# A change to a kernel

A Trainium2 kernel in raw Bass. Each change is traced through the code before it is run; then its result is given, and at the end why.

## The inputs

From the reference program:

~~~python
D_MODEL = 1024
BATCH = 1
SEQ = 512
DEPTH = 1
CHUNK = 64
MIX_WIDTH = D_MODEL
CONV_W = MIX_WIDTH // 2
LRU_W = MIX_WIDTH - CONV_W
N_CONV_HEADS = 8
N_LRU_HEADS = 8
CONV_HD = CONV_W // N_CONV_HEADS
LRU_HD = LRU_W // N_LRU_HEADS
SHORT_CONV_K = 3
LRU_CONV_K = 4
LRU_C = 8.0
N_IN = 3 * CONV_W + 2 * LRU_W
PEER_HEADS = 8
PEER_TOPK = 16
N_KEYS = 128
N_EXPERTS = N_KEYS * N_KEYS
PEER_DK = 128
PEER_DK_HALF = PEER_DK // 2
PEER_BLOCK = 128
EPS = 1e-6
MIX_WIDTH_2 = D_MODEL
MOBA_WIDTH = MIX_WIDTH_2 // 2
MOBA_HEAD_DIM = 64
MOBA_HEADS = MOBA_WIDTH // MOBA_HEAD_DIM
MOBA_BLOCK = 256
MOBA_TOPK = 3
QUERY_CHUNK = 128
GDN_WIDTH = MIX_WIDTH_2 - MOBA_WIDTH
GDN_HEAD_DIM = 128
GDN_HEADS = GDN_WIDTH // GDN_HEAD_DIM
GDN_CONV = 4
GDN_CHUNK = 64
IN_SPLITS = (MOBA_WIDTH,) * 4 + (GDN_WIDTH,) * 4 + (GDN_HEADS, GDN_HEADS)
IN_WIDTH = sum(IN_SPLITS)
RMS_EPS = 1e-6
NEG_INF = -1e30
_drawn_inputs = setup_inputs
def setup_inputs(seed=0):
    out = dict(first_inputs(seed))
    for name, value in second_inputs(seed + 1).items():
        if name != "x":
            out[name + "_2"] = value
    return out
def setup_inputs(seed=0):
    import zlib
    import numpy as np
    out = dict(_drawn_inputs(seed))
    spreads = {}
    factors = {'norm1_g': 3.989, 'b_r': 8.0, 'b_i': 8.0, 'gn_a': 7.615, 'gn_b': 7.588, 'norm2_g': 5.241}
    for name, (base, spread) in spreads.items():
        noise = np.random.default_rng([zlib.crc32(name.encode()), seed]).standard_normal(out[name].shape)
        drawn = base * np.exp(spread * noise) if base else spread * noise
        out[name] = __import__('jax').numpy.asarray(drawn.astype(out[name].dtype))
    for name, factor in factors.items():
        out[name] = (out[name] * factor).astype(out[name].dtype)
    return out
~~~

## The kernel

This version passes the check below. Parts that the changes do not touch are left out, as marked.

~~~python
from contextlib import ExitStack
import concourse.bass as bass
from concourse import mybir
P = 128
D = 1024
KC = D // P
T = 512
TB = T // P
F32 = mybir.dt.float32
F32R = mybir.dt.float32r
U32 = mybir.dt.uint32
ALU = mybir.AluOpType
# ... lines 13 to 15 left out
HEADS = 8
TOPK = 16
N_KEYS = 128
LOWEST = -3.0e38
RAW = 4
SPLIT = 2
U_IN = 0
U_OUT = U_IN + 20
U_Q = U_OUT + 8
U_EU = U_Q + 8
U_EV = U_EU + N_KEYS
U_IN2 = U_EV + N_KEYS
U_OUT2 = U_IN2 + 32
U_END = U_OUT2 + 8
QUAD = 4
WT = 32
# ... lines 32 to 37 stand in the diff
                  ("cbb", 4), ("br", 4), ("bi", 4), ("lam", 4), ("gdn", 1),
                  ("caw", 12), ("cbw", 16), ("c2w", 48), ("bada", 48), ("c", 8), ("alog", 4), ("dtb", 4)):
# ... lines 40 to 87 left out
        for what, tb in (("M", 0), ("M", 1), ("X", 0), ("M", 2), ("X", 1), ("M", 3), ("X", 2), ("X", 3)):
# ... lines 89 to 112 left out
    while len([st for st in steps if st[0] == "pv"]) < MH * TB:
# ... lines 114 to 165 left out
        self.eng, self.sem, self.n, self.at = eng, sem, 0, None
    def post(self, ins):
        ins.then_inc(self.sem, 1)
        self.n += 1
        return self.n
    def wait(self):
        self.eng.wait_ge(self.sem, self.n if self.at is None else self.at + self.n)
    def link(self, ins):
        self.post(ins)
        self.wait()
def build(nc, A, out):
    with ExitStack() as ctx:
        def sb(name, shape, dt=F32):
            return ctx.enter_context(nc.sbuf_tensor(name, shape, dt))
        def sem(name):
            return ctx.enter_context(nc.semaphore(name))
        PS = ctx.enter_context(nc.psum_tensor("PS", [P, 8, 512], F32))
        xres = sb("xres", [P, KC, T])
        act_hi = sb("act_hi", [P, KC, T], F32R)
        act_lo = sb("act_lo", [P, KC, T], F32R)
        raw = sb("raw", [P, RAW, D])
        w_hi = sb("w_hi", [P, SPLIT, D], F32R)
        w_lo = sb("w_lo", [P, SPLIT, D], F32R)
        ident = sb("ident", [P, P])
        ones = sb("ones", [P, P])
        upper = sb("upper", [P, P])
        iota = sb("iota", [P, P])
# ... lines 193 to 198 left out
        def region(name, start, *shape, dt=None):
            n = 1
            for s in shape:
                n *= s
            assert start + n <= ARENA, (name, start + n)
            used[name] = (start, start + n)
            ap = arena[:, start:start + n]
            if dt is not None:
                ap = ap.bitcast(dt)
            if len(shape) == 2:
                ap = ap.rearrange("p (a b) -> p a b", a=shape[0])
            if len(shape) == 3:
                ap = ap.rearrange("p (a b c) -> p a b c", a=shape[0], b=shape[1])
            return ap
# ... lines 213 to 244 left out
        halves = region("halves", 29848, 1, P)[:, 0, :]
# ... lines 246 to 256 stand in the diff
        topv = region("topv", 18688, 16, TOPK)
        topi = region("topi", 18944, 16, TOPK, dt=U32)
        topf = region("topf", 19200, 16, TOPK)
        bestv = region("bestv", 23312, TB * HEADS, TOPK)
        bestp = region("bestp", 19584, HEADS, TOPK, dt=U32)
        pick = region("pick", 19712, 2, 128, dt=U32)
# ... lines 263 to 272 stand in the diff
        IT = region("IT", 8192, TB, 512)
        Dm = region("Dm", 10240, TB, 512)
        DTm = region("DTm", 12288, TB, 512)
# ... lines 276 to 291 left out
        L = region("L", 22528, 3, 512)
# ... lines 293 to 318 left out
        def h4(ap):
# ... lines 320 to 327 stand in the diff
        ada_used = sem("ada_used")
# ... lines 329 to 331 left out
        raw_in = [sem(f"raw_in{i}") for i in range(RAW)]
        pool_made = sem("pool_made")
        pool_chain = sem("pool_chain")
        hi_split = sem("hi_split")
        lo_split = sem("lo_split")
        unit_done = sem("unit_done")
# ... lines 338 to 348 left out
        dve_chain = sem("dve_chain")
# ... lines 350 to 366 left out
        score_sb = sem("score_sb")
        ex_in = sem("ex_in")
        ex_out = sem("ex_out")
        routed_ready = sem("routed_ready")
        route_ps = sem("route_ps")
        route_sb = sem("route_sb")
        gelu_done = sem("gelu_done")
        gel_st = [sem("gel_st0"), sem("gel_st1")]
        hot_ready = sem("hot_ready")
        gate_ps = sem("gate_ps")
        gate_sb = sem("gate_sb")
        gate_st = [sem("gate_st0"), sem("gate_st1")]
# ... lines 379 to 384 stand in the diff
        bank_full = [sem(f"bank_full{b}") for b in range(2, 6)]
# ... lines 386 to 456 left out
        def full(ins, *name):
            ins.then_inc(bank_full[JOBS[name] % 4], 1)
        def freed(ins, *name):
            ins.then_inc(bank_free[JOBS[name] % 4], 1)
        block = ctx.enter_context(nc.Block())
        NQ = N_KEYS // QUAD
# ... lines 463 to 466 left out
        Y_SCALE = (13, 16, 17, 18, 19, 20, 20, 20)
# ... lines 468 to 475 stand in the diff
            if u < 8:
                return "gr", u - 4
            return ("xa", "gc", "gb")[(u - 8) % 3], (u - 8) // 3
        @block.sync
# ... lines 480 to 486 stand in the diff
                    if i >= 4:
                        sp_.wait_ge(ada_used, i - 3)
                    sp_.dma_start(ada_w[:, i % 4, :], A["w_ada"][h][:, 2048 * (i % 2):2048 * (i % 2) + 2048]
                                  ).then_inc(ada_in[i % 4], 16)
            sp_.dma_start(cols[:, :], A["cols"]).then_inc(consts_in, 16)
            ada_half(0)
            sp_.dma_start(xres[:, :, :], A["x"].rearrange("(c p) t -> p c t", p=P)).then_inc(x_in, 16)
            ada_half(1)
            sp_.dma_start(ba_w, A["w_ba"]).then_inc(ba_in, 16)
# ... lines 496 to 521 left out
            def quad(i, b):
                sp_.dma_start(gate_q[:, b, :], gates_d[i].rearrange("a p c n -> (a p) (c n)") if not isinstance(i, int)
                              else gates_d[i].rearrange("p c n -> p (c n)")).then_inc(gq_in[b], 16)
                sp_.dma_start(gel_q[:, b, :], gel_d[i].rearrange("a p c n -> (a p) (c n)") if not isinstance(i, int)
                              else gel_d[i].rearrange("p c n -> p (c n)")).then_inc(eq_in[b], 16)
            def expert_u(first, r):
                for k in range(RAW):
                    sp_.wait_ge(lo_split, r * RAW + (U_EU + first + k - RAW + 1))
                    sp_.dma_start(raw[:, k, :], A["expert_u"][bass.ds(r * RAW + (first + k), 1)].rearrange(
                        "a p n -> (a p) n")).then_inc(raw_in[k], 16)
            ahead = N2 + 8
# ... lines 533 to 539 stand in the diff
            with sp_.Fori(0, (N_KEYS - ahead) // RAW) as r:
                expert_u(ahead, r)
            for k in range(RAW):
                unit(U_EV + k, A["expert_v"][k])
            for b in range(2):
                sp_.wait_ge(gel_st[b], 16 * (N_KEYS // 4))
# ... lines 546 to 552 stand in the diff
                    quad(bass.ds(r * 2 + (b + 2), 1), b)
            for k in range(QUAD):
                unit(U_EV + N_KEYS - QUAD + k, A["expert_v"][N_KEYS - QUAD + k])
            for w in range(32):
                unit(U_IN2 + w, A["w_in2"][w])
            for w in range(8):
                if w == 2:
                    sp_.wait_ge(pv_done, MH * TB)
                    sp_.wait_ge(wu_ready, TB)
# ... lines 562 to 567 left out
        def _(pool):
# ... lines 569 to 593 left out
            def lower(u, k, r=None):
                at = (lambda v: v) if r is None else (lambda v: r + v)
                pool.wait_ge(hi_split, at(u + 1))
                pool.tensor_tensor(w_lo[:, k % SPLIT, :], raw[:, k % RAW, :], w_hi[:, k % SPLIT, :].bitcast(F32),
                                   ALU.subtract).then_inc(lo_split, 1)
# ... lines 599 to 616 left out
            for n in range(LEVELS):
# ... lines 618 to 621 left out
                                              pattern=[[-2 * b, P // (2 * b)], [0, b]], channel_multiplier=1))
# ... lines 623 to 631 stand in the diff
                pool.wait_ge(sq_ready, 24 + i + 1)
                if i > 1:
                    pool.wait_ge(sq_added, i - 1)
                pool.tensor_tensor(xsq, sq[:, 0, :] if i == 1 else xsq, sq[:, i % 2, :], ALU.add).then_inc(sq_added, 1)
            for st in STEPS2:
# ... lines 637 to 645 left out
                if kind == "mask":
                    if n == 0 and tb == 0:
                        pool.wait_ge(at_ready, TB)
# ... lines 649 to 651 left out
                    pool.tensor_tensor(h4(AO[:, tb % 2, :]), h4(AT[:, tb, :]),
# ... lines 653 to 665 stand in the diff
                mm.then_inc(unit_done, 1)
            def squares(first, count, index, mat):
                for c in range(count):
                    square_sum(first, c, count, index, mat)
            def square_sum(first, c, count, index, mat):
                if index >= 2 and c == 0:
                    pe.wait_ge(rms_ready, index - 1)
                pe.wait_ge(sq_ready, first + c + 1)
                mm = pe.matmul(PS[:, 6 + index % 2, :], mat[:, :], sq[:, (first + c) % 2, :],
# ... lines 675 to 679 left out
            def ada_half(h):
                pe.wait_ge(ada_acc, h + 1)
                for n in range(4):
                    mm = pe.matmul(PS[:, 5, 4 * h + n:4 * h + n + 1], acc[:, h % 2, n * P:(n + 1) * P], ones[:, 0:1],
# ... lines 684 to 736 left out
            for c in range(8):
# ... lines 738 to 741 left out
                linear(U_Q + c, U_Q + c, (U_Q + c) % 3, split=16 if c == 0 else None)
                if U_Q + c in ADA_AFTER:
                    ada_half(ADA_AFTER[U_Q + c])
# ... lines 745 to 764 stand in the diff
                    pe.wait_ge(gate_sb, at(g - 3))
                pe.wait_ge(hot_ready, at(g + 1))
                for t in range(GROUP):
                    s = (GROUP * k + t) % ONEHOT
                    mm = pe.matmul(PS[:, 2 + k % 4, t * P:(t + 1) * P], hot_i[:, s, :], hot_j[:, s, :],
                                   start=True, stop=True)
                mm.then_inc(gate_ps, 1)
# ... lines 772 to 786 stand in the diff
                        for n in range(3):
                            mm = pe.transpose(PS[:, 2, n * P:(n + 1) * P], routed_sb[tb][:, n, :], ident[:, :])
                        mm.then_inc(route_ps, 1)
# ... lines 790 to 794 left out
            with pe.Fori(0, (N2 - N1) // 8 - 1) as r:
                for k in range(8):
                    both(8 + k, r * 8, r * 16)
# ... lines 798 to 822 stand in the diff
                wait_free(pe, *name)
                for h in range(GH):
                    mm = pe.matmul(PS[:, b, h * P:(h + 1) * P], lhs(h), rhs(h), start=True, stop=True)
                full(mm, *name)
            def both_sums(i, c):
# ... lines 828 to 830 left out
                mm = pe.matmul(PS[:, 7, :], fin2[:, c, :], sq[:, i % 2, :], start=(i == 0), stop=(i == KC - 1))
                mm.then_inc(sq_used, 1)
# ... lines 833 to 838 left out
            def turned(name, src, n=4):
                b = bank(*name)
                wait_free(pe, *name)
                for h in range(n):
                    mm = pe.transpose(PS[:, b, h * P:(h + 1) * P], src(h), ident[:, :])
# ... lines 844 to 973 left out
        def _(act):
            chain = Chain(act, act_chain)
            def upper_part(u, k, r=None):
                at = (lambda v: v) if r is None else (lambda v: r + v)
                if r is None:
                    act.wait_ge(raw_in[k % RAW], 16 * (u // RAW + 1))
                else:
                    act.wait_ge(raw_in[k % RAW], r * (16 // RAW) + 16 * (u // RAW + 1))
                if r is not None or u >= SPLIT:
                    act.wait_ge(unit_done, at(u - SPLIT + 1))
                act.activation(w_hi[:, k % SPLIT, :], raw[:, k % RAW, :], ACT.Copy).then_inc(hi_split, 1)
# ... lines 985 to 1071 left out
            for c in range(8):
                act.wait_ge(unit_done, U_Q + c + 1)
                upper_part(U_Q + c + SPLIT, U_Q + c + SPLIT)
                act.activation(qT[:, c, :], PS[:, (U_Q + c) % 3, :], ACT.Copy).then_inc(q_sb, 1)
            for n in range(TB * 4):
# ... lines 1077 to 1082 stand in the diff
                upper_part(U_EU + u + SPLIT, k + SPLIT, r)
                b = (k // 2) % 2
                if not first and k % 2 == 0:
                    if r is None:
# ... lines 1087 to 1100 stand in the diff
                    store_gel(u, u, 0)
            with act.Fori(0, N1 // QUAD - 1) as r:
                for k in range(4):
                    expert_act(4 + k, k, r * 4)
                    if k % 2:
# ... lines 1106 to 1112 stand in the diff
            def gate_copy(g, k, b, r=None):
                at = (lambda v: v) if r is None else (lambda v: r + v)
                act.wait_ge(gate_ps, at(g + 1))
                t0 = (GROUP * k) % WT
                act.activation(stage_w[:, b, :].rearrange("p (j t) -> p j t", t=WT)[:, :, t0:t0 + GROUP],
                               PS[:, 2 + k % 4, :].rearrange("p (t j) -> p j t", t=GROUP), ACT.Copy).then_inc(gate_sb, 1)
            def eight(r=None):
                for k in range(8):
# ... lines 1121 to 1128 left out
                    if r is not None and k % 4 == 0:
                        act.wait_ge(gate_st[b], r * 16 + 16)
                    for g in (2 * k, 2 * k + 1):
                        gate_copy(g + (0 if r is None else 16), g, b, rg)
                    if k % 4 == 3:
                        n = 8 * (b + 1) + (0 if r is None else 16)
                        act.wait_ge(gate_sb, n if r is None else r * 16 + n)
                        if r is None:
                            dst = gates_d[:, :, b, :].rearrange("q p n -> p q n")
                        else:
# ... lines 1139 to 1145 stand in the diff
            with act.Fori(0, (N_KEYS - N2) // QUAD) as r:
                for k in range(QUAD):
# ... lines 1148 to 1156 stand in the diff
            for i, c in enumerate(X_ORDER):
                act.wait_ge(x_ready, 8 + i + 1)
                act.activation(act_hi[:, c, :], xres[:, c, :], ACT.Copy, scale=fgain[:, c:c + 1]).then_inc(ahi_ready, 1)
# ... lines 1160 to 1167 left out
            for st in STEPS2:
# ... lines 1169 to 1217 left out
                if kind == "tokens":
                    wait_full(act, "kt", tb)
                    act.wait_ge(tok_dve, tb + 1)
                    for h in range(GH):
                        ins = act.activation(cv[:, 4 + h, t], PS[:, bank("kt", tb), h * P:(h + 1) * P], ACT.Copy,
                                             scale=egcum[:, 32 + 4 * tb + h:33 + 4 * tb + h])
# ... lines 1224 to 1227 left out
                if kind == "solve":
# ... lines 1229 to 1231 left out
                    act.activation(AT[:, tb, :], PS[:, bank("u", tb), :], ACT.Copy).then_inc(wu_ready, 1)
                    act.wait_ge(wu_ready, tb + 1)
                    freed(act.nop(), "u", tb)
                if kind == "scan":
                    wait_full(act, "o", tb)
                    act.activation(otok[:, :, t], h4(PS[:, bank("o", tb), :]), ACT.Copy).then_inc(o_ready, 1)
                    act.wait_ge(o_ready, tb + 1)
                    freed(act.nop(), "o", tb)
# ... lines 1240 to 1246 stand in the diff
                if kind == "gsquare":
                    if n == 0:
                        act.wait_ge(bank_full[JOBS[("o", 0)] % 4], JOBS[("o", 0)] // 4 + 1)
                    for h in range(GH):
                        if n:
                            act.wait_ge(gsq_ready, 4 * (n - 1) + h + 1)
                        act.activation(gscratch[:, h, :], otok[:, h, t], ACT.Square,
                                       accum_out=gsum[:, 4 * n + h:4 * n + h + 1]).then_inc(gsq_ready, 1)
                if kind == "groot":
                    own = slice(0, 12) if n == 0 else slice(12, 16)
                    act.wait_ge(gsq_ready, own.stop)
                    act.activation(grms[:, own], gsum[:, own], ACT.Sqrt, bias=eps, scale=1.0 / P).then_inc(g_root, 1)
                if kind == "logits":
                    act.wait_ge(nm_ready, n + 1)
                    w = (n % 4 + 1) * P
                    act.activation(L[:, n % 3, 0:w], L[:, n % 3, 0:w], ACT.Exp, bias=nmax[:, n:n + 1],
                                   accum_out=psum_[:, n:n + 1]).then_inc(e_ready, 1)
# ... lines 1264 to 1278 left out
        def _(dve):
# ... lines 1280 to 1438 left out
            def add_square(c):
                dve.wait_ge(sq_ready, 16 + c + 1)
                if c:
                    dve.wait_ge(sq_used, 16 + c)
                    ins = v.tensor_tensor(rms[:, 0, :], rms[:, 0, :], sq[:, c % 2, :], ALU.add)
                else:
                    dve.wait_ge(rinv_ready, 9)
                    ins = v.tensor_copy(rms[:, 0, :], sq[:, 0, :])
                ins.then_inc(sq_used, 1)
            for c in range(8):
# ... lines 1449 to 1455 left out
                dve.wait_ge(unit_done, U_OUT + c + 1)
                v.scalar_tensor_tensor(out=xres[:, c, :], in0=PS[:, (U_OUT + c) % 3, :], scalar=ada[:, 16 + c:17 + c],
                                       in1=xres[:, c, :], op0=ALU.mult, op1=ALU.add).then_inc(x_ready, 1)
# ... lines 1459 to 1463 left out
            for h in (10, 11):
# ... lines 1465 to 1480 stand in the diff
                        chain.link(v.max(topv[:, n, 0:8], s))
# ... lines 1482 to 1511 left out
                v.tensor_tensor(bv, bv, zt.unsqueeze(2).to_broadcast([P, HEADS, TOPK]), ALU.subtract).then_inc(ex_in, 1)
                chain.link(v.tensor_copy(pickf[:, :, :], pick[:, :, :]))
                tf = topf[:, :, :].rearrange("p (h c) k -> p h c k", c=2)
                for c in range(2):
                    e3 = eq.rearrange("p (n a) -> p n a", a=16)
                    chain.link(v.tensor_tensor(e3, pickf[:, c, :].unsqueeze(2).to_broadcast([P, 128, 16]),
                                               iota16.unsqueeze(1).to_broadcast([P, 128, 16]), ALU.is_equal))
                    for h in range(HEADS):
                        eh = eq[:, 256 * h:256 * h + 256].rearrange("p (n a) -> p n a", a=16)
# ... lines 1521 to 1576 stand in the diff
                chain.post(v.tensor_scalar(fin2[:, c, :], ones[:, :], fsq[:, c:c + 1], None, ALU.mult))
            chain.wait()
            dve.nop().then_inc(fg_ready, 1)
            dve.wait_ge(fg_ready, 1)
            dve.wait_ge(unit_done, U_IN2)
# ... lines 1582 to 1587 stand in the diff
                    c = X_ORDER[i - 1]
                    dve.wait_ge(x_ready, 8 + i)
                    dve.wait_ge(ahi_ready, 24 + i)
                    v.scalar_tensor_tensor(out=act_lo[:, c, :], in0=xres[:, c, :], scalar=fgain[:, c:c + 1],
                                           in1=act_hi[:, c, :].bitcast(F32), op0=ALU.mult,
                                           op1=ALU.subtract).then_inc(alo_ready, 1)
# ... lines 1594 to 1614 left out
            for st in STEPS2:
# ... lines 1616 to 1737 left out
                if kind == "X":
# ... lines 1739 to 1745 left out
                    if n < LEVELS - 1:
                        freed(dve.nop(), "x", n, tb)
                    freed(dve.nop(), "xt", n, tb)
# ... lines 1749 to 1755 stand in the diff
                    per_head(VB[:, tb % 2, :], ("vt", tb), beta, 4 * tb)
                    chain.wait()
                    freed(dve.nop(), "kt", tb)
                    freed(dve.nop(), "vt", tb)
                    dve.nop().then_inc(tok_dve, 1)
                if kind == "read" and tb:
                    wait_full(dve, "ws", tb)
                    v.tensor_tensor(M1[:, tb % 2, :], AT[:, tb, :], PS[:, bank("ws", tb), :], ALU.subtract).then_inc(vn_ready, 1)
# ... lines 1764 to 1842 left out
def units(w, order=None):
# ... lines 1844 to 1847 left out
def kernel(**inputs):
# ... lines 1849 to 1854 left out
    e = {
# ... lines 1856 to 1861 left out
        "w_i": a["w_i"][0],
# ... lines 1863 to 1868 stand in the diff
    e["w_out2"] = units(a["w_out_2"][0])
    e["w_ba"] = w2[:, 4096:].reshape(KC, P, 8).transpose(1, 0, 2).reshape(P, 64)
    vectors = dict(n1=a["norm1_g"], n2=a["norm2_g"], fin=a["final_g"], pre2=a["norm_pre_w_2"], post2=a["norm_post_w_2"],
                   gn=_np.concatenate([a["gn_a"], a["gn_b"]], axis=-1), cbb=a["conv_b_b"], br=a["b_r"], bi=a["b_i"],
# ... lines 1873 to 1884 left out
~~~

## The check

Each version is built for the chip and then run in the instruction-level simulator with its race detector on. The run must end, and the outputs must be finite and agree with the reference within bounds. A version can fail by a data race, a semaphore race, a deadlock, NaN or inf, wrong values, a read of memory that it has not written, or a refusal by the build. The simulator fills memory that was never written with NaN and refuses most reads of bytes that still belong to an earlier tile. The race detector takes semaphore waits and drains, with what follows from them, as order. Queue order serves between TensorE's matmuls and transposes, except in the row-tile case below; on another engine it does not order a compute instruction's write after an earlier compute instruction's read, whatever the distance. It also counts as data races, when nothing orders them, two engines on one PSUM bank and 32-partition quadrant, reads included; two matmuls from different row tiles of one tiling mode into one bank and quadrant; and two Pool instructions in which different Q7 cores both read or both write the same 16 partitions, the cores being counted from each operand's start partition. A wait on an engine's compute instruction covers its earlier compute instructions. Most reads of SBUF or PSUM bytes last written under another tensor's name are refused, padding included.

## Change 1, to the kernel above

~~~diff
--- before.py
+++ after.py
@@ -32,6 +32,11 @@
 GROUP = 4
 ONEHOT = 16
 TOK_PER_UNIT = 8
+TD = 384
+GT = TD // P
+TB_ORDER = (3, 0, 1, 2)
+RING = 6
+SLOTS = 128
 COLS = {}
 _n = 0
 for _name, _k in (("n1", 8), ("n2", 8), ("fin", 8), ("pre2", 8), ("post2", 8), ("gn", 8),
@@ -246,11 +251,16 @@
         ba_w = region("ba_w", 29976, 1, 64)[:, 0, :]
         S = region("S", 0, TB * HEADS * 2, N_KEYS)
         stage_w = region("stage_w", 0, 2, N_KEYS * WT)
+        htok = region("htok", 24600, 1, D)[:, 0, :]
+        hsum = region("hsum", 25624, KC, P)
+        vacc = region("vacc", 25624, 1, D)[:, 0, :]
+        rows = [region(f"rows{i}", at, 1, D)[:, 0, :] for i, at in
+                enumerate((26648, 29592, 16384, 17408, 14336, 15360))]
         qT = region("qT", 8192, HEADS, T)
         hot_i = region("hot_i", 8192, ONEHOT, P)
         hot_j = region("hot_j", 8192 + ONEHOT * P, ONEHOT, P)
         keys = region("keys", 12288, HEADS, 256)
-        gel = region("gel", 12288, 2, 1024)
+        gel = region("gel", 12288, 2, 2 * TD)
         cand = region("cand", 14336, HEADS, 256)
         eq = region("eq", 16384, 2048, 1)[:, :, 0]
         rep = region("rep", 18432, 1, 256)[:, 0, :]
@@ -263,10 +273,14 @@
         pickf = region("pickf", 19968, 2, 128)
         zs = region("zs", 23824, 2, TB * HEADS)
         routed_sb = [region(f"routed{i}", 20240 + 384 * i, 3, 128) for i in range(TB)]
-        routeT = region("routeT", 21776, 3, T)
-        gate_q = region("gate_q", 0, 2, 2048)
-        gel_q = region("gel_q", 4096, 2, 2048)
-        craw = region("craw", 14336, 2, 512)
+        routeT = region("routeT", 21776, 3, TD)
+        row_f = region("row_f", 22928, 1, 128)[:, 0, :]
+        row_i = region("row_i", 23056, 1, 128, dt=U32)[:, 0, :]
+        dots = region("dots", 23888, 1, SLOTS)[:, 0, :]
+        dgel = region("dgel", 24016, 1, SLOTS)[:, 0, :]
+        gate_q = region("gate_q", 0, 2, QUAD * TD)
+        gel_q = region("gel_q", 3072, 2, QUAD * TD)
+        craw = region("craw", 8192, 2, TD)
         cv = region("cv", 0, 12, T)
         th2 = region("th2", 6144, 2, T)
         AT = region("AT", 6144, TB, 512)
@@ -320,8 +334,8 @@
             return ap.rearrange("p (h n) -> p h n", h=GH)
         def dram(name, shape):
             return nc.dram_tensor(name, shape, F32).ap()
-        gates_d = dram("gates_d", [N_KEYS // QUAD, P, T // WT, QUAD * WT])
-        gel_d = dram("gel_d", [N_KEYS // QUAD, P, QUAD, T])
+        gates_d = dram("gates_d", [N_KEYS // QUAD, P, TD // WT, QUAD * WT])
+        gel_d = dram("gel_d", [N_KEYS // QUAD, P, QUAD, TD])
         consts_in = sem("consts_in")
         x_in = sem("x_in")
         ada_in = [sem(f"ada_in{i}") for i in range(4)]
@@ -379,6 +393,18 @@
         gq_in = [sem("gq_in0"), sem("gq_in1")]
         eq_in = [sem("eq_in0"), sem("eq_in1")]
         craw_ready = sem("craw_ready")
+        hsum_ready = sem("hsum_ready")
+        htok_ps = sem("htok_ps")
+        htok_ready = sem("htok_ready")
+        rows_known = sem("rows_known")
+        rows_got = [sem(f"rows_got{i}") for i in range(RING)]
+        rows_used = sem("rows_used")
+        dots_gelu = sem("dots_gelu")
+        dots_ready = sem("dots_ready")
+        coef_ready = sem("coef_ready")
+        vacc_ready = sem("vacc_ready")
+        tail_done = sem("tail_done")
+        dve_lo = sem("dve_lo")
         chi_ready = sem("chi_ready")
         clo_ready = sem("clo_ready")
         done_out = sem("done_out")
@@ -468,8 +494,31 @@
         GATE_BANKS = ((3, 4), (6, 7))
         X_ORDER = (6, 7, 0, 1, 2, 3, 4, 5)
         GATES = 5
-        N1 = 48
-        N2 = N1 + T // TOK_PER_UNIT
+        N1 = 64
+        N2 = N1 + TD // TOK_PER_UNIT
+        DOTS_IN_U = [(3 * d) // 2 for d in range(64)]
+        DOTS_AFTER = 20
+        DOTS_IN_V = [v // 2 for v in range(SLOTS - 64 - DOTS_AFTER)]
+        SUMS_FROM, SUMS_TO = 30, 126
+        SUMS_IN_V = [SUMS_FROM + (SUMS_TO - SUMS_FROM) * d // SLOTS for d in range(SLOTS)]
+        def consumed(s):
+            if s < 64:
+                return N1 + DOTS_IN_U[s] // 2 - 1
+            if s < 64 + DOTS_AFTER:
+                return N2 + 2 * (s - 64) // 3
+            v = DOTS_IN_V[s - 64 - DOTS_AFTER] if s < SLOTS else SUMS_IN_V[s - SLOTS]
+            return N_KEYS + max(v - 2, 1)
+        def fetched_at(s):
+            return max(consumed(s) - 3, N1 + 1 if s < RING else consumed(s - RING) + 1)
+        def lowered(u):
+            if u < U_EV:
+                return lo_split, u + 1
+            if u < U_IN2:
+                n = u - U_EV
+                if n % 4 == 3:
+                    return dve_lo, n // 4 + 1
+                return lo_split, U_EV + 3 * (n // 4) + n % 4 + 1
+            return lo_split, u + 1 - N_KEYS // 4
         def z_of(u):
             if u < 4:
                 return "xr", u
@@ -480,7 +529,7 @@
         def _(sp_):
             def unit(u, src):
                 if u >= RAW:
-                    sp_.wait_ge(lo_split, u - RAW + 1)
+                    sp_.wait_ge(*lowered(u - RAW))
                 sp_.dma_start(raw[:, u % RAW, :], src).then_inc(raw_in[u % RAW], 16)
             def ada_half(h):
                 for i in (2 * h, 2 * h + 1):
@@ -533,7 +582,7 @@
             with sp_.Fori(0, ahead // RAW) as r:
                 expert_u(0, r)
             for b in range(2):
-                sp_.wait_ge(gate_st[b], 16 * (T // WT // 2))
+                sp_.wait_ge(gate_st[b], 16 * (TD // WT // 2))
                 sp_.wait_ge(gel_st[b], 16 * 2)
             quad(0, 0)
             quad(1, 1)
@@ -546,7 +595,10 @@
             with sp_.Fori(0, NQ // 2 - 1) as r:
                 for b in range(2):
                     for k in range(QUAD):
-                        sp_.wait_ge(lo_split, r * 8 + (U_EV + 4 * b + k + 1))
+                        if k < 3:
+                            sp_.wait_ge(lo_split, r * 6 + (U_EV + 3 * b + k + 1))
+                        else:
+                            sp_.wait_ge(dve_lo, r * 2 + (b + 1))
                         sp_.dma_start(raw[:, k, :], A["expert_v"][bass.ds(r * 8 + (4 * b + k + 4), 1)].rearrange(
                             "a p n -> (a p) n")).then_inc(raw_in[k], 16)
                     sp_.wait_ge(craw_ready, r * 8 + 4 * (b + 1))
@@ -623,9 +675,24 @@
                 chain.link(pool.affine_select(out=odd, in_=odd, compare_op=ALU.is_ge, fill=0.0, base=b - 1,
                                               pattern=[[2 * b, P // (2 * b)], [0, b]], channel_multiplier=-1))
             pool.nop().then_inc(pool_made, 1)
-            with pool.Fori(0, (U_IN2 - U_EU) // RAW) as r:
-                for k in range(RAW):
-                    lower(U_EU + k, k, r * RAW)
+            pool.nop()
+            def fetch(s):
+                if s == 0:
+                    pool.wait_ge(rows_known, 1)
+                if s >= RING:
+                    pool.wait_ge(rows_used, s - RING + 1)
+                table = A["expert_u_rows"] if s < SLOTS else A["expert_v"].rearrange("j i n -> (j i) n")
+                pool.indirect_dma_start(out=rows[s % RING], out_offset=None, in_=table,
+                                        in_offset=bass.IndirectOffsetOnAxis(ap=row_i[:, s % SLOTS:s % SLOTS + 1], axis=0)
+                                        ).then_inc(rows_got[s % RING], 16)
+            fetched = 0
+            for n in range(2 * N_KEYS):
+                if n < N_KEYS or n % 4 != 3:
+                    lower(U_EU + n, n)
+                while fetched < 2 * SLOTS and fetched_at(fetched) <= n:
+                    fetch(fetched)
+                    fetched += 1
+            assert fetched == 2 * SLOTS
             for u in range(U_IN2, U_IN2 + SPLIT):
                 lower(u, u)
             for i in range(1, KC):
@@ -653,13 +720,16 @@
                                        masks[:, n, :].unsqueeze(1).to_broadcast([P, GH, P]), ALU.mult).then_inc(ao_ready, 1)
         @block.tensor
         def _(pe):
-            def linear(u, k, bank, r=None, split=None, order=range(KC), between=None):
-                pe.wait_ge(lo_split, u + 1 if r is None else r + (u + 1))
+            def linear(u, k, bank, r=None, split=None, order=range(KC), between=None, n_tok=T):
+                if r is None:
+                    pe.wait_ge(*lowered(u))
+                else:
+                    pe.wait_ge(lo_split, r + (u + 1))
                 for i, c in enumerate(order):
                     if split is not None:
                         pe.wait_ge(alo_ready, split + i + 1)
                     for n, (w, x) in enumerate(((w_hi, act_hi), (w_lo, act_hi), (w_hi, act_lo))):
-                        mm = pe.matmul(PS[:, bank, :], w[:, k % SPLIT, c * P:(c + 1) * P], x[:, c, :],
+                        mm = pe.matmul(PS[:, bank, 0:n_tok], w[:, k % SPLIT, c * P:(c + 1) * P], x[:, c, 0:n_tok],
                                        start=(i == 0 and n == 0), stop=(i == KC - 1 and n == 2))
                     if between:
                         between(i, c)
@@ -745,20 +815,24 @@
             pe.wait_ge(q_sb, 8)
             pe.wait_ge(keys_in, 32)
             for n in range(TB * 4):
-                tb, hp = n // 4, n % 4
+                tb, hp = TB_ORDER[n // 4], n % 4
                 if n >= 2:
                     pe.wait_ge(score_sb, n - 1)
                 for e in range(2):
                     mm = pe.matmul(PS[:, 3 + n % 2, 256 * e:256 * e + 256], qT[:, 2 * hp + e, tb * P:(tb + 1) * P],
                                    keys[:, 2 * hp + e, :], start=True, stop=True)
                 mm.then_inc(score_ps, 1)
+            pe.wait_ge(hsum_ready, 1)
+            for c in range(KC):
+                mm = pe.transpose(PS[:, 6 + c // 4, (c % 4) * P:(c % 4 + 1) * P], hsum[:, c, :], ident[:, :])
+            mm.then_inc(htok_ps, 1)
             pe.wait_ge(q_sb, 8)
             for k in range(2):
-                linear(U_EU + k, k, k)
+                linear(U_EU + k, k, k, n_tok=TD)
             with pe.Fori(0, (N1 - 2) // 2) as r:
                 for k in range(2):
                     pe.wait_ge(gelu_done, r * 2 + (k + 1))
-                    linear(U_EU + 2 + k, k, k, r * 2)
+                    linear(U_EU + 2 + k, k, k, r * 2, n_tok=TD)
             def gate_group(g, k, r=None, first=False):
                 at = (lambda v: v) if r is None else (lambda v: r + v)
                 if not first:
@@ -772,15 +846,15 @@
             def both(k, r_u, r_g):
                 at = N1 + k
                 pe.wait_ge(gelu_done, at - 1 if r_u is None else r_u + (at - 1))
-                linear(U_EU + at, k, k % 2, r_u)
+                linear(U_EU + at, k, k % 2, r_u, n_tok=TD)
                 for g in (2 * k, 2 * k + 1):
                     gate_group(g, g, r_g)
             for k in range(8):
                 if k < 2:
                     pe.wait_ge(gelu_done, N1 + k - 1)
-                    linear(U_EU + N1 + k, k, k)
+                    linear(U_EU + N1 + k, k, k, n_tok=TD)
                 if k == 0:
-                    for tb in range(TB):
+                    for tb in range(GT):
                         pe.wait_ge(routed_ready, tb + 1)
                         if tb:
                             pe.wait_ge(route_sb, tb)
@@ -798,25 +872,33 @@
             with pe.Fori(0, (N_KEYS - N2) // 2) as r:
                 for k in range(2):
                     pe.wait_ge(gelu_done, r * 2 + (N2 + k - 1))
-                    linear(U_EU + N2 + k, k, k, r * 2)
+                    linear(U_EU + N2 + k, k, k, r * 2, n_tok=TD)
             def experts(b, k, r=None, start=False, stop=False):
-                at = (lambda v: v) if r is None else (lambda v: r + v)
-                pe.wait_ge(lo_split, at(U_EV + b + 1))
+                at = (lambda v: v) if r is None else (lambda v: r * 4 + v)
+                if k == 3:
+                    pe.wait_ge(dve_lo, b // 4 + 1 if r is None else r + (b // 4 + 1))
+                else:
+                    n = U_EV + 3 * (b // 4) + k + 1
+                    pe.wait_ge(lo_split, n if r is None else r * 3 + n)
                 pe.wait_ge(clo_ready, at(b + 1))
                 for c in range(KC):
                     for n, (w, x) in enumerate(((w_hi, act_hi), (w_lo, act_hi), (w_hi, act_lo))):
-                        mm = pe.matmul(PS[:, c, :], w[:, k % SPLIT, c * P:(c + 1) * P], x[:, k % 2, :],
+                        mm = pe.matmul(PS[:, c, 0:TD], w[:, k % SPLIT, c * P:(c + 1) * P], x[:, k, 0:TD],
                                        start=(start and n == 0), stop=(stop and n == 2), skip_group_check=True)
                 mm.then_inc(unit_done, 1)
             pe.wait_ge(gelu_done, N_KEYS)
-            pe.wait_ge(gate_sb, T // GROUP)
-            experts(0, 0, start=True)
-            experts(1, 1)
-            with pe.Fori(0, N_KEYS // 2 - 2) as r:
-                for k in range(2):
-                    experts(2 + k, k, r * 2)
-            experts(N_KEYS - 2, 0)
-            experts(N_KEYS - 1, 1, stop=True)
+            pe.wait_ge(gate_sb, TD // GROUP)
+            pe.wait_ge(htok_ready, 2)
+            for k in range(4):
+                experts(k, k, start=(k == 0))
+            with pe.Fori(0, N_KEYS // 4 - 2) as r:
+                for k in range(4):
+                    experts(4 + k, k, r)
+            for k in range(4):
+                experts(N_KEYS - 4 + k, k, stop=(k == 3))
+            pe.wait_ge(vacc_ready, 1)
+            for c in range(KC):
+                pe.transpose(PS[:, c, TD:T], vacc[:, c * P:(c + 1) * P], ident[:, :]).then_inc(tail_done, 1)
             pe.wait_ge(pool_made, 4)
             def heads(name, lhs, rhs, at=None):
                 b = bank(*name)
@@ -1077,6 +1159,9 @@
                 act.wait_ge(score_ps, n + 1)
                 act.activation(S[:, 4 * n:4 * n + 4, :].rearrange("p a b -> p (a b)"), PS[:, 3 + n % 2, :],
                                ACT.Copy).then_inc(score_sb, 1)
+            for b in range(2):
+                act.wait_ge(htok_ps, 1)
+                act.activation(htok[:, 512 * b:512 * b + 512], PS[:, 6 + b, :], ACT.Copy).then_inc(htok_ready, 1)
             def expert_act(u, k, r=None, first=False):
                 at = (lambda v: v) if r is None else (lambda v: r + v)
                 act.wait_ge(unit_done, at(U_EU + u + 1))
@@ -1087,14 +1172,14 @@
                         act.wait_ge(gel_st[b], 16 * (u // 4))
                     else:
                         act.wait_ge(gel_st[b], r * 4 + 16 * (u // 4))
-                act.activation(gel[:, b, 512 * (k % 2):512 * (k % 2) + 512], PS[:, k % 2, :], ACT.Gelu).then_inc(gelu_done, 1)
+                act.activation(gel[:, b, TD * (k % 2):TD * (k % 2) + TD], PS[:, k % 2, 0:TD], ACT.Gelu).then_inc(gelu_done, 1)
             def store_gel(u, k, quad_index, r=None):
                 b = (k // 2) % 2
                 act.wait_ge(gelu_done, u + 1 if r is None else r + (u + 1))
                 dst = gel_d[quad_index]
                 dst = dst.rearrange("p c n -> p (c n)") if isinstance(quad_index, int) else \
                     dst.rearrange("a p c n -> (a p) (c n)")
-                act.dma_start(dst[:, 1024 * b:1024 * b + 1024], gel[:, b, :]).then_inc(gel_st[b], 16)
+                act.dma_start(dst[:, 2 * TD * b:2 * TD * (b + 1)], gel[:, b, :]).then_inc(gel_st[b], 16)
             for u in range(4):
                 expert_act(u, u, first=True)
                 if u % 2:
@@ -1106,7 +1191,7 @@
                         store_gel(4 + k, k, bass.ds(r + 1, 1), r * 4)
             act.wait_ge(ex_in, TB)
             act.activation(bestv[:, :, :], bestv[:, :, :], ACT.Exp).then_inc(ex_out, 1)
-            for tb in range(TB):
+            for tb in range(GT):
                 act.wait_ge(route_ps, tb + 1)
                 act.activation(routeT[:, :, tb * P:(tb + 1) * P], PS[:, 2, 0:384].rearrange("p (a b) -> p a b", a=3),
                                ACT.Copy).then_inc(route_sb, 1)
@@ -1139,7 +1224,7 @@
                             dst = gates_d[:, :, bass.ds(r * 2 + (b + 2), 1), :].rearrange("q p a n -> p q (a n)")
                         act.dma_start(dst, stage_w[:, b, :].rearrange("p (q n) -> p q n", n=QUAD * WT)
                                       ).then_inc(gate_st[b], 16)
-            act.wait_ge(routed_ready, TB)
+            act.wait_ge(routed_ready, GT)
             eight()
             with act.Fori(0, (N2 - N1) // 8 - 1) as r:
                 eight(r)
@@ -1148,9 +1233,15 @@
                     expert_act(N2 + k, k, r * 4)
                     if k % 2:
                         store_gel(N2 + k, k, bass.ds(r + N2 // QUAD, 1), r * 4)
-            with act.Fori(0, N_KEYS // 4 - 1) as r:
+            before = DOTS_IN_V[-1] // 4 + 1
+            with act.Fori(0, before) as r:
                 for k in range(4):
                     upper_part(U_EV + 2 + k, k + 2, r * 4)
+            act.wait_ge(rows_used, SLOTS)
+            act.activation(dgel[:, :], dots[:, :], ACT.Gelu).then_inc(dots_gelu, 1)
+            with act.Fori(0, N_KEYS // 4 - 1 - before) as r:
+                for k in range(4):
+                    upper_part(U_EV + 4 * before + 2 + k, k + 2, r * 4)
             for u in range(N_KEYS - 2, N_KEYS + SPLIT):
                 upper_part(U_EV + u, u)
             act.wait_ge(fg_ready, 1)
@@ -1240,7 +1331,7 @@
                 if kind == "values":
                     wait_full(act, "av", tb)
                     if tb == 0:
-                        act.wait_ge(lo_split, U_OUT2)
+                        act.wait_ge(*lowered(U_OUT2 - 1))
                     act.activation(avt[:, tb, :], PS[:, bank("av", tb), :], ACT.Copy).then_inc(avt_ready, 1)
                     act.wait_ge(avt_ready, tb + 1)
                     freed(act.nop(), "av", tb)
@@ -1465,16 +1556,19 @@
                 weighted(h)
             dve.wait_ge(ada_done, 12)
             chain.link(v.tensor_tensor(ada[:, 40:48], PS[:, 5, 40:48], col("bada", 40, 8), ALU.add))
+            own = slice(TD, T)
+            v.tensor_tensor(hsum[:, :, :], act_hi[:, :, own].bitcast(F32), act_lo[:, :, own].bitcast(F32),
+                            ALU.add).then_inc(hsum_ready, 1)
             iota16 = iota[:, 0:16]
-            for tb in range(TB):
-                if tb:
+            for p, tb in enumerate(TB_ORDER):
+                if p:
                     chain.wait()
                 for h in range(HEADS):
                     if h % 2 == 0:
-                        dve.wait_ge(score_sb, 4 * tb + h // 2 + 1)
+                        dve.wait_ge(score_sb, 4 * p + h // 2 + 1)
                     for c in range(2):
                         n = 2 * h + c
-                        s = S[:, 16 * tb + n, :]
+                        s = S[:, 16 * p + n, :]
                         r = rep[:, 128 * c:128 * c + 128]
                         if h:
                             dve.wait_ge(dve_chain, chain.n - 5)
@@ -1521,56 +1615,96 @@
                         chain.post(v.tensor_tensor(eh, eh, tf[:, h, c, :].unsqueeze(1).to_broadcast([P, 16, 16]), ALU.mult))
                     chain.wait()
                     chain.link(v.tensor_reduce(routed_sb[tb][:, c, :], e3, AX_X, ALU.add))
+            chain.link(v.tensor_scalar(row_f, routed_sb[GT][:, 1, :], float(N_KEYS), None, ALU.mult))
+            chain.link(v.tensor_tensor(row_f, row_f, routed_sb[GT][:, 0, :], ALU.add))
+            v.tensor_copy(row_i, row_f).then_inc(rows_known, 1)
             dve.wait_ge(ex_out, 1)
             chain.link(v.tensor_reduce(zs[:, 0, :], bestv[:, :, :], AX_X, ALU.add))
             chain.link(v.reciprocal(zs[:, 1, :], zs[:, 0, :]))
-            for tb in range(TB):
+            own = slice(HEADS * GT, HEADS * GT + HEADS)
+            chain.post(v.tensor_tensor(routed_sb[GT][:, 2, :].rearrange("p (h k) -> p h k", h=HEADS), bestv[:, own, :],
+                                       zs[:, 1, own].unsqueeze(2).to_broadcast([P, HEADS, TOPK]), ALU.mult))
+            for tb in range(GT):
                 own = slice(HEADS * tb, HEADS * tb + HEADS)
                 v.tensor_tensor(routed_sb[tb][:, 2, :].rearrange("p (h k) -> p h k", h=HEADS), bestv[:, own, :],
                                 zs[:, 1, own].unsqueeze(2).to_broadcast([P, HEADS, TOPK]), ALU.mult).then_inc(routed_ready, 1)
-            def hot(g, r=None, rt=None, first=False):
-                if not first:
-                    dve.wait_ge(gate_ps, g - 3 if r is None else r + (g - 3))
-                for t in range(GROUP):
-                    tok = GROUP * g + t
-                    s = tok % ONEHOT
-                    at = slice(tok, tok + 1) if r is None else bass.ds(rt + tok, 1)
-                    v.tensor_scalar(hot_i[:, s, :], iota[:, :], routeT[:, 0, at], None, ALU.is_equal)
-                    ins = v.tensor_scalar(hot_j[:, s, :], iota[:, :], routeT[:, 1, at], routeT[:, 2, at],
-                                          ALU.is_equal, ALU.mult)
-                ins.then_inc(hot_ready, 1)
-            dve.wait_ge(route_sb, TB)
-            for g in range(4):
-                hot(g, first=True)
-            with dve.Fori(0, T // GROUP // 4 - 1) as r:
-                for g in range(4):
-                    hot(4 + g, r * 4, r * 16)
-            def weigh(b, q, kq, r=None, first=False):
-                at = (lambda n: n) if r is None else (lambda n: r + n)
+            def hot(g):
+                if g >= 4:
+                    dve.wait_ge(gate_ps, g - 3)
+                at = slice(GROUP * g, GROUP * g + GROUP)
+                s = slice(GROUP * g % ONEHOT, GROUP * g % ONEHOT + GROUP)
+                numbers = iota[:, :].unsqueeze(1).to_broadcast([P, GROUP, P])
+                def each(n):
+                    return routeT[:, n, at].unsqueeze(2).to_broadcast([P, GROUP, P])
+                chain.post(v.tensor_tensor(hot_j[:, s, :], numbers, each(1), ALU.is_equal))
+                chosen = chain.n
+                chain.post(v.tensor_tensor(hot_i[:, s, :], numbers, each(0), ALU.is_equal))
+                dve.wait_ge(dve_chain, chosen)
+                v.tensor_tensor(hot_j[:, s, :], hot_j[:, s, :], each(2), ALU.mult).then_inc(hot_ready, 1)
+            def row_dot(s):
+                dve.wait_ge(rows_got[s % RING], 16 * (s // RING + 1))
+                v.tensor_tensor_reduce(out=rows[s % RING], in0=rows[s % RING], in1=htok, scale=1.0, scalar=0.0,
+                                       op0=ALU.mult, op1=ALU.add, accum_out=dots[:, s:s + 1]).then_inc(rows_used, 1)
+            def row_sum(k):
+                s = SLOTS + k
+                dve.wait_ge(rows_got[s % RING], 16 * (s // RING + 1))
+                if k:
+                    dve.wait_ge(rows_used, s)
+                    v.scalar_tensor_tensor(out=vacc, in0=rows[s % RING], scalar=dots[:, k:k + 1], in1=vacc,
+                                           op0=ALU.mult, op1=ALU.add).then_inc(rows_used, 1)
+                else:
+                    dve.wait_ge(coef_ready, 1)
+                    v.tensor_scalar(vacc, rows[s % RING], dots[:, 0:1], None, ALU.mult).then_inc(rows_used, 1)
+            dve.wait_ge(route_sb, GT)
+            dve.wait_ge(htok_ready, 2)
+            done = 0
+            for g in range(TD // GROUP):
+                hot(g)
+                while done < 64 and DOTS_IN_U[done] == g:
+                    row_dot(done)
+                    done += 1
+            for s in range(64, 64 + DOTS_AFTER):
+                row_dot(s)
+            def weigh(b, q, kq):
                 k = b % 2
-                if not first:
-                    dve.wait_ge(clo_ready, at(b - 1))
+                if b >= 2:
+                    dve.wait_ge(clo_ready, b - 1)
                 g = gate_q[:, q, :].rearrange("p (c j t) -> p c j t", j=QUAD, t=WT)[:, :, kq, :]
-                e = gel_q[:, q, 512 * kq:512 * kq + 512].rearrange("p (c t) -> p c t", t=WT)
+                e = gel_q[:, q, TD * kq:TD * kq + TD].rearrange("p (c t) -> p c t", t=WT)
                 v.tensor_tensor(craw[:, k, :].rearrange("p (c t) -> p c t", t=WT), g, e, ALU.mult).then_inc(craw_ready, 1)
-                dve.wait_ge(craw_ready, at(b + 1))
-                dve.wait_ge(unit_done, U_EV if first else at(U_EV + b - 1))
-                v.tensor_copy(act_hi[:, k, :], craw[:, k, :]).then_inc(chi_ready, 1)
-                dve.wait_ge(chi_ready, at(b + 1))
-                v.tensor_tensor(act_lo[:, k, :], craw[:, k, :], act_hi[:, k, :].bitcast(F32),
+                dve.wait_ge(craw_ready, b + 1)
+                dve.wait_ge(unit_done, max(U_EV, U_EV + b - 3))
+                v.tensor_copy(act_hi[:, b % 4, 0:TD], craw[:, k, :]).then_inc(chi_ready, 1)
+                dve.wait_ge(chi_ready, b + 1)
+                v.tensor_tensor(act_lo[:, b % 4, 0:TD], craw[:, k, :], act_hi[:, b % 4, 0:TD].bitcast(F32),
                                 ALU.subtract).then_inc(clo_ready, 1)
-            dve.wait_ge(gate_ps, T // GROUP)
-            for q in range(2):
-                dve.wait_ge(gq_in[q], 16)
-                dve.wait_ge(eq_in[q], 16)
-                for kq in range(QUAD):
-                    weigh(4 * q + kq, q, kq, first=(4 * q + kq < 2))
-            with dve.Fori(0, NQ // 2 - 1) as r:
-                for q in range(2):
-                    dve.wait_ge(gq_in[q], r * 16 + 32)
-                    dve.wait_ge(eq_in[q], r * 16 + 32)
-                    for kq in range(QUAD):
-                        weigh(8 + 4 * q + kq, q, kq, r * 8)
+            def lower_one(n):
+                dve.wait_ge(hi_split, U_EV + n + 1)
+                v.tensor_tensor(w_lo[:, n % SPLIT, :], raw[:, n % RAW, :], w_hi[:, n % SPLIT, :].bitcast(F32),
+                                ALU.subtract).then_inc(dve_lo, 1)
+            dve.wait_ge(gate_ps, TD // GROUP)
+            done, summed = 64 + DOTS_AFTER, 0
+            for b in range(N_KEYS + 2):
+                if b < N_KEYS:
+                    q = b // QUAD % 2
+                    if b % QUAD == 0:
+                        dve.wait_ge(gq_in[q], 16 * (b // 8 + 1))
+                        dve.wait_ge(eq_in[q], 16 * (b // 8 + 1))
+                    weigh(b, q, b % QUAD)
+                if b >= 2 and (b - 2) % 4 == 3:
+                    lower_one(b - 2)
+                if b == SUMS_FROM:
+                    dve.wait_ge(dots_gelu, 1)
+                    v.tensor_tensor(dots[:, :], dgel[:, :], routed_sb[GT][:, 2, :], ALU.mult).then_inc(coef_ready, 1)
+                while done < SLOTS and DOTS_IN_V[done - 64 - DOTS_AFTER] == b:
+                    row_dot(done)
+                    done += 1
+                while summed < SLOTS and SUMS_IN_V[summed] == b:
+                    row_sum(summed)
+                    summed += 1
+            assert done == SLOTS and summed == SLOTS
+            dve.wait_ge(rows_used, 2 * SLOTS)
+            dve.nop().then_inc(vacc_ready, 1)
             chain.post(v.tensor_tensor(fgain, col("fin", 0, 8), col("pre2", 0, 8), ALU.mult))
             chain.link(v.tensor_tensor(fsq, col("fin", 0, 8), col("fin", 0, 8), ALU.mult))
             for c in range(KC):
@@ -1582,6 +1716,7 @@
             for i in range(9):
                 if i < 8:
                     c = X_ORDER[i]
+                    dve.wait_ge(tail_done, c + 1)
                     v.scalar_tensor_tensor(out=xres[:, c, :], in0=PS[:, c, :], scalar=ada[:, 40 + c:41 + c],
                                            in1=xres[:, c, :], op0=ALU.mult, op1=ALU.add).then_inc(x_ready, 1)
                 if i:
@@ -1749,7 +1884,7 @@
                     dve.nop().then_inc(d_ready, 1)
                 if kind == "tokens":
                     if tb == 0:
-                        dve.wait_ge(lo_split, U_OUT2 + 2)
+                        dve.wait_ge(*lowered(U_OUT2 + 1))
                     if tb >= 2:
                         wait_full(dve, "u", tb - 2)
                     per_head(KB[:, tb % 2, :], ("kt", tb), bge, 4 * tb)
@@ -1863,6 +1998,7 @@
         "keys": a["sub_keys"][0].transpose(1, 3, 0, 2),
         "expert_u": a["expert_u"][0].reshape(N_KEYS, N_KEYS, KC, P).transpose(1, 3, 2, 0).reshape(N_KEYS, P, D),
         "expert_v": a["expert_v"][0].reshape(N_KEYS, N_KEYS, D).transpose(1, 0, 2),
+        "expert_u_rows": a["expert_u"][0].reshape(N_KEYS, N_KEYS, D).transpose(1, 0, 2).reshape(-1, D),
     }
     w2 = a["w_in_2"][0]
     e["w_in2"] = units(w2[:, :4096], [4 * b + m for b in (4, 5, 6, 0, 1, 2, 3, 7) for m in range(4)])
~~~

### Trace

1. Hunks, in order.
- Constants: TD=384, GT=3, TB_ORDER=(3,0,1,2), RING=6, SLOTS=128.
- Regions: new `htok`, `hsum`/`vacc`, `rows`, `row_f`, `row_i`, `dots`, `dgel`; smaller `gel`, `routeT`, `gate_q`, `gel_q`; `craw` moves to 8192.
- DRAM `gates_d` and `gel_d` shrink to 384 tokens. New semaphores are added, among them `rows_got[6]`, `rows_used`, `dve_lo`.
- N1 goes from 48 to 64; `consumed`, `fetched_at` and `lowered` are new.
- SP waits are recounted. Pool is unrolled with indirect gathers. PE uses 384 columns and four `act` slots and adds transposes.
- ACT copies `htok` and applies Gelu to `dots`. DVE does row dots, row sums and every fourth V lowering.
- The last hunks recount two waits and add `expert_u_rows`.

2. Region arithmetic. `routeT` is 21776+1152=22928, `row_f` ends at 23056, `row_i` at 23184, `bestv` is 23312..23824, `zs` ends at 23888, `dots` at 24016, `dgel` at 24144. `gel` ends at 13824, below `rows4` at 14336. `rows2` and `rows3` cover `eq` (16384..18432); `rows4` and `rows5` cover `cand`. `v.tensor_copy(row_i, row_f).then_inc(rows_known, 1)` follows the last `eq` and `cand` use on DVE, and fetch(0) waits for it. `rows1` is 29592..30616 and covers `halves` (29848) and `ba_w` (29976..30040). `ba_w` is loaded at the start, and `w_ba` belongs to the second layer. Is it read after the gathers? Its readers are in left-out lines, as is the value of ARENA. This remains open.

3. Is N2 consistent? N2=64+48=112, as 48+64=112 before, so `ahead`=120 still divides by 4. `eight` runs 1+5 times, 16 groups each: 96 groups=384/4. Stage stores number 12, six per buffer, matching `16 * (TD // WT // 2)`=96. A gate quad holds 12*128=1536=4*384 elements. The two gel halves of 768 fill 1536.

4. `hsum` reads `act_hi` and `act_lo` tail columns on DVE. Is the engine's own last `act_lo` write waited for? `dve.wait_ge(ada_done, 12)` precedes it. The last ada halves appear tied to `ADA_AFTER[U_Q + c]`, after PE has waited `alo_ready` with split=16. That table is left out, but the printed placement gives the order. PE transposes eight blocks into banks 6 and 7 after `hsum_ready`; ACT copies after `htok_ps`; PE waits `htok_ready` 2 before experts reuse those banks. Bank 5's ada read precedes `hsum_ready` on DVE.

5. Scores: PE position n uses tb=TB_ORDER[n//4], ACT stores at 4n, DVE reads 16*p+n and waits `4 * p + h // 2 + 1`. These agree. `routed_sb[3]` gives i in row 0 and j in row 1; `row_f`=j*128+i. `expert_u_rows` is transposed to (j, i) and `expert_v` is rearranged "j i n -> (j i) n". Both match, and values to 16383 are exact in fp32.

6. `hot(g)`: slots 4g%16..+3. For g≥4, `gate_ps` ≥ g-3 means group g-4 is finished, the last reader of those slots. The in-place multiply waits for `chosen`, the `hot_j` comparison. `hot_ready` on the last instruction covers `hot_i`. Operands are [P,4,128] with broadcasts.

7. Lowering counts: U_EU=36, U_EV=164, U_IN2=292. Pool lowers V units with n%4≠3, so after V `lo_split`=164+96=260, and `lowered(292)` is 261. In SP's loop at r=0,b=0,k=3 it waits `dve_lo` 1 (unit 3); at r=14,b=1,k=2 it waits 164+84+3+3=254, unit 118: 164+3*29+2+1=254. PE: experts(7,3,r=0) waits `dve_lo` 2; experts(127,3) waits 32. DVE lowers n at b=n+2, last at b=129. `range(N_KEYS + 2)` reaches it. The `w_lo[1]` write by DVE for n=3 follows `hi_split`, which follows unit 1's completion.

8. `act_hi[:, b%4]` reuse: DVE waits U_EV+b-3, which is unit b-4 done. At b=7 that is unit 3, lowered at b=5. There is no cycle. `craw` reuse waits `clo_ready` b-1. The first `craw` write over `hot_i` follows `gate_ps` 96.

9. Can Pool's gathers deadlock?
- U phase: s=0..7 are fetched at n=65. fetch(7) needs row 1, used after hot(1), which has no gate wait; PE reaches the transposes after unit 64, already lowered. s=9 at n=66 needs hot(4), hence group 0 in unit 65. s=10 at n=67 needs hot(6), hence group 2 in unit 65.
- Border: s=84 is fetched at n=126 and needs row 78, used after the gates. s=90 is fetched at n=130 and needs row 84, used at b=0; DVE wants row 90 at b=3. Lowering V2 needs unit V0 done, and `clo` for it exists.
- End of dots: s=127 is wanted at b=21 and fetched at n=145, V17, which needs unit 15 done. DVE has lowered 19.
- Sums: s=128 is wanted at b=30, fetched at n=153. s=255 is wanted at b=125, `consumed`=251, so the fetch falls before 255. No cycle appears.

10. ACT's Gelu waits `rows_used` 128 after 6 loop trips (V2..V25). V25 needs unit 23, which needs DVE past b=23, after the last dot at 21. DVE waits `dots_gelu` at b=30, which ACT reaches. The remaining 25 trips begin at V26 and end at V125; V126 onward follows. The `raw_in` count adds 16 per trip.

11. Ring semaphores: fetch(s) waits `rows_used` s-5, so row s-6 is consumed before its slot is refilled, and each `rows_got` has one DMA in flight, as the Trainium skill's DMA page (Bandwidth & Descriptors) asks in its one-semaphore-per-slot rule. The in-place dot output is complete by the same wait. row_sum(k) waits `rows_used`=128+k, so the previous `vacc` has landed. The first waits `coef_ready`.

12. Tail: transposes into `PS[:, c, TD:T]` follow the final matmuls on PE. The Trainium skill's PSUM page says `first_mm` clears bits and leaves data, so columns 0..383 survive and nothing accumulates afterwards. DVE waits `tail_done` c+1 before reading bank c; with c=6 first, later transposes touch only bank 7. `vacc_ready` follows `rows_used` 256. `fin2` is written by DVE around then without waiting for the transposes; whether it overlaps `vacc` is in left-out lines.

13. `wait_ge(*lowered(U_OUT2 - 1))` gives 292 rather than 324, reachable. SBUF: the named tensors take 83968 bytes; the arena total cannot be formed.

14. Weighing: counts, ring, banks and the interleaving with Pool all close. What stays open is placement: `rows1` over `ba_w`, and unseen neighbours of `htok` and `vacc`. A surviving raw `ba_w` would give wrong values. The riskiest new access is the gather into a reused ring slot, closed by `pool.wait_ge(rows_used, s - RING + 1)`. The printed lines point to a pass.

Verdict before the run: it passes the check (chance of passing: 77 in 100).

### Result

The version passed the check. It also gave the right result on a Trainium2 chip.

## Why change 1 passed

A near version deadlocked:

~~~text
DeadlockException: Deadlock detected!
simulate(): machine quiescent with 47 timeline(s) still parked — deadlock:
  core 0 I-11066: parked on SemWait { wait: SyncWait { sync_type: semaphore, id: 118, ant_name: Some("unit_done"), wait_mode: sem_ge_imm, wait_value: Some(164), wait_reg: None }, receive_overhead_ns: 7 }
  core 0 I-1286: parked on SemWait { wait: SyncWait { sync_type: semaphore, id: 177, ant_name: Some("rows_used"), wait_mode: sem_ge_imm, wait_value: Some(85), wait_reg: None }, receive_overhead_ns: 8 }
[cut]
~~~

From that version to this one:

~~~diff
--- before.py
+++ after.py
@@ -502,12 +502,13 @@
         SUMS_FROM, SUMS_TO = 30, 126
         SUMS_IN_V = [SUMS_FROM + (SUMS_TO - SUMS_FROM) * d // SLOTS for d in range(SLOTS)]
-        def slot_unit(s):
+        def consumed(s):
             if s < 64:
                 return N1 + DOTS_IN_U[s] // 2 - 1
             if s < 64 + DOTS_AFTER:
                 return N2 + 2 * (s - 64) // 3
-            if s < SLOTS:
-                return N_KEYS + DOTS_IN_V[s - 64 - DOTS_AFTER] - 3
-            return N_KEYS + SUMS_IN_V[s - SLOTS] - 3
+            v = DOTS_IN_V[s - 64 - DOTS_AFTER] if s < SLOTS else SUMS_IN_V[s - SLOTS]
+            return N_KEYS + max(v - 2, 1)
+        def fetched_at(s):
+            return max(consumed(s) - 3, N1 + 1 if s < RING else consumed(s - RING) + 1)
         def lowered(u):
             if u < U_EV:
@@ -689,5 +690,5 @@
                 if n < N_KEYS or n % 4 != 3:
                     lower(U_EU + n, n)
-                while n > N1 and fetched < 2 * SLOTS and slot_unit(fetched) <= n + 3:
+                while fetched < 2 * SLOTS and fetched_at(fetched) <= n:
                     fetch(fetched)
                     fetched += 1
~~~

The easiest break is a Pool gather waiting for a ring slot that DVE frees only after units Pool has not yet lowered. In the near version `slot_unit(90)` is 128+3-3=128, so `slot_unit(fetched) <= n + 3` issues fetch(90) at n=125. That fetch waits `rows_used` 90-6+1=85, meaning row 84 is consumed. DVE consumes row 84 at b=0, after `weigh(0)`, which waits `unit_done` for `max(U_EV, U_EV + b - 3)`=164, all 128 U units. U units 126 and 127 stand behind the blocked fetch in Pool's program. Both waits appear in the message: `unit_done` 164 and `rows_used` 85. It names no engine, but in the printed code only Pool's fetch(90) waits `rows_used` 85. `unit_done` 164 is the wait in DVE's `weigh(0)`; ACT's own wait for 164, at U unit 127, comes only after its wait for 163.

In the passing version `consumed(84)` is 128+max(0-2,1)=129, and `fetched_at(90)` is max(129-3, 129+1)=130. U127 is lowered at n=127, before that fetch. V2, lowered just before it, needs only V0 finished, hence `clo_ready` 1 from b=0. The protecting term is `consumed(s - RING) + 1`. The floor `max(v - 2, 1)` only adds margin for this fetch: without it, `consumed(84)` would be 126 and fetch(90) would come at n=127, still after U127 is lowered. The deciding rule comes from the code: Pool's stream is in order, so a wait in it also holds back every later `lower`. The chip run gave the right result too.

The trace in hindsight. Step 9 decided it: its border case puts fetch(90) at n=130, needing row 84 used at b=0, which is the very pair the near version got wrong. Recounted, two of its other figures hold as well: s=127 at n=145 and s=128 at n=153. Step 10's "needs DVE past b=23" is a loose bound: V23 is lowered by DVE at b=25, still short of the `dots_gelu` wait at b=30. Steps 2, 12 and 13 left doubts on unprinted lines: `rows1` over `ba_w`, `fin2` against `vacc`, and the arena total. The pass settles these for the checker; the right result on the chip shows no damage in that run.

To carry over. When gathers into a slot ring are interleaved with weight lowering on one in-order engine, find for each gather the consumer that frees its slot, and check that everything this consumer waits for is issued earlier on that engine. Test the border between two phases by hand.
